# A change to a kernel

A Trainium2 kernel in raw Bass. Each change is traced through the code before it is run; then its result is given, and at the end why.

## The inputs

From the reference program:

~~~python
D_MODEL = 1024
BATCH = 1
SEQ = 512
DEPTH = 1
DEC_BATCH = 1
DEC_SEQ = 32
PAST_LEN = 256
CHUNK = 64
EPS = 1e-6
MLA_HEADS = 8
Q_LORA = 256
KV_LORA = 128
NOPE_DIM = 64
ROPE_DIM = 32
V_DIM = 64
ROPE_THETA = 10000.0
QBLK = 128
GLA_HEADS = 4
GLA_DK = 128
GLA_DV = 256
GATE_RANK = 16
GATE_TEMP = 16.0
GLA_BLOCK = 16
N_GROUPS = 4
EXPERTS_PER_GROUP = 8
N_EXPERTS = 32
TOP_K = 2
EXPERT_FF = 512
ROUTE_BLOCK = 128
IN_SPLITS = (Q_LORA, KV_LORA, ROPE_DIM, GLA_HEADS * GLA_DK, GLA_HEADS * GLA_DK, GLA_HEADS * GLA_DV, GATE_RANK, GLA_HEADS * GLA_DV, D_MODEL, D_MODEL)
IN_COLS = Q_LORA + KV_LORA + ROPE_DIM + 2 * GLA_HEADS * GLA_DK + 2 * GLA_HEADS * GLA_DV + GATE_RANK + 2 * D_MODEL
kernel_name = "streaming_mla_gla_hier_moe"
~~~

## The kernel

This version passes the check below. Parts that the changes do not touch are left out, as marked.

~~~python
from contextlib import ExitStack
import numpy as np
import concourse.bass as bass
from concourse import mybir
ALU = mybir.AluOpType
ACT = mybir.ActivationFunctionType
AX = mybir.AxisListType
F32 = mybir.dt.float32
F32R = mybir.dt.float32r
BF16 = mybir.dt.bfloat16
U32 = mybir.dt.uint32
I32 = mybir.dt.int32
P = 128
D = 1024
SEQ, DEC, PAST = 512, 32, 256
TOK = SEQ + DEC
HALF = TOK // 2
NT = 5
# ... lines 19 to 21 left out
HEADS, Q_LORA, KV_LORA, NOPE, ROPE, VD = 8, 256, 128, 64, 32, 64
QK = NOPE + ROPE
ATT_SCALE = float(1.0 / np.sqrt(QK))
GH, DK, DV, RANK = 4, 128, 256, 16
# ... lines 26 to 30 left out
NBLK = NE + NOVER
PAIRS = NE // 2
NSETS = 3
# ... lines 34 to 44 left out
CONST_AT = {}
# ... lines 46 to 52 left out
def shape_constants():
    c = np.zeros((P, NCONST), np.float32)
    def put(name, a):
        at, n = CONST_AT[name]
# ... lines 57 to 72 left out
    put("base", np.arange(NE) * float(SLOTS))
    put("steps", np.arange(1, 9) * float(SLOTS))
# ... lines 75 to 80 left out
    put("blk_start", np.arange(1, NBLK) * float(SLOTS))
    put("tok_p", (r[:, None] + 1) * valid)
    put("tok_i", np.arange(NT) * float(P) * valid)
    put("half", (r[:, None] >= SLOTS) - 4.0)
    return c
EARLY_GR = 4
# ... lines 87 to 101 stand in the diff
WT = weight_tiles()
# ... lines 103 to 123 stand in the diff
LAST_OUT = {}
for _o, (_k, _j, _w) in enumerate(OUT):
    if _w is not None:
# ... lines 127 to 133 stand in the diff
    return DEC, SEQ, SEQ, PAST + DEC
def split_columns(n):
    return 4 * P if WT[n][0] == "wa" else D
class Steps:
    def __init__(self, eng, sem):
        self.eng, self.sem, self.n = eng, sem, 0
# ... lines 140 to 144 left out
def hT_high(nc, act, i, hTf_ready, hT_hi, hT_f, hT_hi_ready):
    act.wait_ge(hTf_ready, i + 1)
    nc.scalar.copy(hT_hi[:, :, i * P:i * P + ROWS[i]], hT_f[i][:, :, 0:ROWS[i]]).then_inc(hT_hi_ready, 1)
# ... lines 148 to 162 left out
def _build(nc, t, ctx):
    def sem(name):
        return ctx.enter_context(nc.semaphore(name))
    def flat(name):
        return t[name].rearrange("a b c -> (a b) c")
    BASE = 16512
    class Region:
        def __init__(self, at):
            self.at = at
        def __call__(self, name, shape, dt=F32, after=None):
            n = 1
            for s in shape[1:]:
                n *= s
            size = n * mybir.dt.size(dt)
            h = nc.alloc_sbuf_tensor_at(name, shape, dt, offset=self.at)
            self.at += (size + 31) // 32 * 32
            return h
    R = Region(BASE)
    X = R("x_rows", [P, NT, D])
    cst = R("cst", [P, NCONST])
    mean256 = R("mean256", [P, P])
    mean128 = R("mean128", [P, P])
    ones = R("ones", [P, P])
    eps_col = R("eps_col", [P, 1])
    qlow = R("qlow", [1, P], BF16)
    khigh = R("khigh", [1, P], BF16)
    g_mix = R("g_mix", [P, KD])
    g_q = R("g_q", [P, 2])
    g_kv = R("g_kv", [P, 1])
# ... lines 192 to 197 stand in the diff
    w_g2 = R("w_g2", [RANK + 1, GH * DK])
    st_x = R("st_x", [P, 6, NT])
    meta = R("meta", [1, NOVER + 1], I32)
    G1 = R("gather_at", [P, NBLK])
    S1 = R("scatter_at", [P, NBLK])
    gidx = R("gidx", [P, 1], U32)
    sidx = [R(f"sidx{n}", [P, 1], U32) for n in range(2)]
    gate = R("gate", [P, 2, NT])
    RING = R.at
    raw = [R(f"raw{n}", [P, D]) for n in range(NRAW)]
    whi = [R(f"whi{n}", [P, D], F32R) for n in range(NHIGH)]
    wlo = [R(f"wlo{n}", [P, D], F32R) for n in range(NSPLIT)]
    HT = R.at
    hT_hi = R("hT_hi", [P, KD, TOK], F32R)
    hT_lo = R("hT_lo", [P, KD, TOK], F32R)
    ARENA = R.at
    LAST = 229344
    A = Region(ARENA)
    oa_hi = A("oa_hi", [P, 4, TOK], F32R)
    oa_lo = A("oa_lo", [P, 4, TOK], F32R)
    glr = A("glr", [RANK + 1, TOK])
    AFTER_OA = A.at
    w_kv = A("w_kv", [P, D])
    ckvA = A("ckvA", [P, KEYS])
    kpeA = A("kpeA", [P, KEYS])
    VALUES = A.at
    V = A("V", [P, 7, HEADS * VD])
# ... lines 225 to 234 stand in the diff
    kr = A("kr", [P, TOK])
# ... lines 236 to 241 stand in the diff
    cqs = Q_("cqs", [P, 2, TOK])
    rq = Q_("rq", [P, TOK])
    S_ = Region(SM)
# ... lines 245 to 284 stand in the diff
    E_ = Region(YT)
# ... lines 286 to 292 stand in the diff
    K_ = Region(RING)
    xsb = K_("xsb", [P, D])
# ... lines 295 to 298 left out
    W_ = Region(K_.at)
    parts = [W_(f"we{n}", [P, 4096]) for n in range(3 * NSETS)]
    we = [parts[1:4], parts[4:7], [parts[0], parts[7], parts[8]]]
    PART = 16384
    assert K_.at + PART >= HT and K_.at + 6 * PART <= YT and K_.at + 7 * PART <= MG and W_.at >= F_.at
    RT = W_.at
    M_ = Region(RING + 4096)
# ... lines 306 to 313 left out
    vacant = M_("vacant", [P, NBLK])
    assert M_.at <= K_.at
    Z_ = Region(K_.at + PART)
    zc = [Z_(f"zc{n}", [P, 2, D]) for n in range(NT)]
    zo = [Z_(f"zo{n}", [P, D]) for n in range(NT)]
    def con(name, rows=P):
        at, n = CONST_AT[name]
        return cst[0:rows, at:at + n]
    proj = ctx.enter_context(nc.psum_tensor("proj", [P, 2, 2, 512], F32))
    bank = ctx.enter_context(nc.psum_tensor("bank", [P, 4, 512], F32))
    rows = nc.dram_tensor("token_rows", (TOK, D), F32, kind="Internal").ap()
    ys = nc.dram_tensor("expert_out", (4 * TOK, FF), F32, kind="Internal").ap()
# ... lines 326 to 334 left out
    proj_read = [sem(f"proj_read{n}") for n in range(2)]
# ... lines 336 to 354 left out
    proj_done = sem("proj_done")
# ... lines 356 to 360 left out
    q_ready = sem("q_ready")
    cache_T = sem("cache_T")
# ... lines 363 to 392 left out
    S_ready = sem("S_ready")
# ... lines 394 to 399 left out
    mg_ready = sem("mg_ready")
# ... lines 401 to 446 left out
    y_ready = sem("y_ready")
    y_last = sem("y_last")
# ... lines 449 to 454 stand in the diff
    consts_set = sem("consts_set")
    act_seq, dve_seq = sem("act_seq"), sem("dve_seq")
    def chunk_views(L, c):
# ... lines 458 to 460 left out
        def part(at, n):
            return ex[:, at:at + n]
        late = exq[c % 2]
        return (part(0, n0).rearrange("p (h s l) -> p h s l", h=GH, s=ns),
                part(n0, n1).rearrange("p (h s l) -> p h s l", h=GH, s=ns),
                part(n0 + n1, n1).rearrange("p (h l) -> p h l", h=GH),
                late[:, 0:n1].rearrange("p (h l) -> p h l", h=GH),
                late[:, GH * P:GH * P + GH].rearrange("p (h l) -> p h l", h=GH))
    T_ = Region(RT)
# ... lines 470 to 492 left out
    def _(sp):
        def weight_source(n):
            kind, j = WT[n]
            dst = raw[n % NRAW]
# ... lines 497 to 514 left out
        def load_weights(n):
            if n >= NRAW:
                sp.wait_ge(w_split, n - NRAW + 1)
            for dst, src in weight_source(n):
                sp.dma_start(dst, src).then_inc(w_loaded[n % NRAW], 16)
# ... lines 520 to 531 left out
        for part in range(2):
            sp.dma_start(w_kv[:, part * FF:(part + 1) * FF].rearrange("p (h c) -> p h c", c=NOPE),
                         w_ukv.rearrange("p (h t c) -> p t h c", t=2, c=NOPE)[:, part]).then_inc(kv_loaded, 16)
        sp.dma_start(caches[:, 0, :, :], t["cache_ckv"].rearrange("a b (c p) d -> p (a b c) d", p=P)).then_inc(caches_loaded, 16)
# ... lines 536 to 549 stand in the diff
                sp.dma_start(t["krope_prompt"].rearrange("a b (c p) d -> p (a b c) d", p=P), kbuf[:, 0:4, :]).then_inc(lat_stored, 16)
# ... lines 551 to 564 stand in the diff
            src = w[e:e + 1] if isinstance(e, int) else w[bass.ds(e, 1)]
            sp.dma_start(we[s][part][:, :], src.rearrange("o p n -> (o p) n")).then_inc(we_loaded[s][part], 16)
        sp.wait_ge(proj_done, OUT_INDEX["wb", 7] + 1)
# ... lines 568 to 573 stand in the diff
            sp.wait_ge(h2_ready, i + 1)
            sp.dma_start(rows[i * P:i * P + ROWS[i], :], h2[0:ROWS[i], i, :]).then_inc(rows_stored, 16)
# ... lines 576 to 596 left out
        with sp.If(n_more > 0):
            with sp.Fori(0, NOVER) as b:
                with sp.If(b < n_more):
                    e = sp.value_load(meta[0:1, bass.ds(b, 1)], min_val=0, max_val=NE - 1)
                    sp.wait_ge(more_free, b + 1)
                    for part in range(3):
                        w = (w_eg, w_eu, w_ed)[part]
                        sp.dma_start(we[0][part][:, :], w[bass.ds(e, 1)].rearrange("o p n -> (o p) n")).then_inc(more_w, 16)
# ... lines 605 to 609 left out
        for i in range(NT):
# ... lines 611 to 614 left out
            dst = flat("y_prompt")[i * P:(i + 1) * P, :] if i < 4 else flat("y_sample")
            sp.dma_start(dst, zo[i][0:ROWS[i], :]).then_inc(y_stored, 16)
        sp.wait_ge(y_stored, 16 * NT)
        sp.wait_ge(S_stored, 32)
        sp.wait_ge(lat_stored, 64)
    @block.gpsimd
    def _(pool):
        def split(n):
            c = split_columns(n)
            pool.wait_ge(w_high, n + 1)
            if n >= NSPLIT:
                pool.wait_ge(proj_done, LAST_OUT[n - NSPLIT] + 1)
# ... lines 627 to 632 left out
        def low_output(h):
            two = slice(2 * h, 2 * h + 2)
            pool.wait_ge(ob_high, h + 1)
            nc.gpsimd.tensor_tensor(ob_lo[:, two, :], gqk[:, two, :], ob_hi[:, two, :].bitcast(F32),
                                    ALU.subtract).then_inc(ob_ready, 1)
        def gate_output(h):
# ... lines 639 to 646 stand in the diff
                gate_output(h)
            for h in low_outputs_after.get(WT[n], ()):
# ... lines 649 to 662 left out
        for c in range(2):
            nc.gpsimd.tensor_tensor(q_i[:, c * NT:(c + 1) * NT, :], is_blk[:, c * NT:(c + 1) * NT, :],
                                    con("tok_i").unsqueeze(2).to_broadcast([P, NT, NBLK]), ALU.mult)
# ... lines 666 to 691 left out
                    pool.wait_ge(more_stored, b * 16 + 16)
                    pool.sem_inc(more_free, 1)
# ... lines 694 to 699 stand in the diff
            nc.gpsimd.tensor_tensor(zo[i][0:r, :], zo[i][0:r, :], g_fin[0:r, :], ALU.mult).then_inc(y_ready, 1)
    @block.tensor
    def _(pe):
        ident = con("ident")
        emitted = [0]
        def take(kind, j):
            o = emitted[0]
            assert OUT[o][:2] == (kind, j), (OUT[o], kind, j)
            emitted[0] += 1
            if o >= 2:
                pe.wait_ge(proj_read[o % 2], o // 2)
            return o, o % 2
        def add_x(slot, j):
            for i in range(NT):
                r = ROWS[i]
                for half in range(2):
                    a, b = max(i * P, half * HALF), min(i * P + r, (half + 1) * HALF)
                    if a < b:
# ... lines 718 to 731 stand in the diff
                    pe.wait_ge(ob_ready, k // 2 + 1)
                at = (k * 4 + j % 4) * P if kind == "uq" else k * P
                for half in range(2):
                    mm = pe.matmul(proj[:, slot, half, 0:HALF], w[:, at:at + P], r[:, k, half * HALF:(half + 1) * HALF],
# ... lines 736 to 742 stand in the diff
            pe.wait_ge(xn_ready, i + 1)
            if i >= 2:
                pe.wait_ge(hTf_ready, i - 1)
            for k in range(KD):
                at = (k % 4) * P
                mm = pe.transpose(bank[:, 2 * (i % 2) + k // 4, at:at + r], xn[i % 2][0:r, k * P:(k + 1) * P], ident[0:r, 0:r])
            mm.then_inc(xT_ready, 1)
        pe.wait_ge(hT_ready, NT)
        product("cq", 0)
        product("cq", 1)
        product("kv", 0)
        product("kr", 0)
        product("gr", 0)
        pe.wait_ge(consts_set, 1)
        pe.wait_ge(hTf_ready, NT)
        pe.wait_ge(proj_read[1], OUT_INDEX["cq", 1] // 2 + 1)
        pe.wait_ge(proj_read[0], OUT_INDEX["cq", 0] // 2 + 1)
# ... lines 760 to 764 left out
        pe.wait_ge(proj_read[0], OUT_INDEX["kv", 0] // 2 + 1)
# ... lines 766 to 774 left out
        mm.then_inc(cache_T, 1)
# ... lines 776 to 783 left out
        pe.transpose(bank[0:DEC, 2, 256:256 + ROPE], kpeA[64:96, SEQ + PAST:KEYS], ident[64:96, 64:96]).then_inc(out_T, 1)
# ... lines 785 to 790 left out
        for b in range(7):
            o, slot = take("V", b)
            r = P if b < 6 else DEC
            pe.matmul(proj[0:r, slot, 0, :], ckvA[:, b * P:b * P + r], w_kv[:, FF:2 * FF], start=True, stop=True)\
                .then_inc(proj_done, 1)
        def keys(hp):
            o, slot = take("K", hp)
            for half in range(2):
                mm = pe.matmul(proj[:, slot, half, 0:KEYS // 2], w_kv[:, hp * P:(hp + 1) * P],
                               ckvA[:, half * (KEYS // 2):(half + 1) * (KEYS // 2)], start=True, stop=True)
            mm.then_inc(proj_done, 1)
        def scores(u):
            hp, i, a = UNITS[u]
            h = 2 * hp + a
            r, q0, k0, n = unit_shape(i)
            if i == 0 and a == 0:
                ko = OUT_INDEX["K", hp]
                pe.wait_ge(proj_read[ko % 2], ko // 2 + 1)
                pe.wait_ge(q_ready, h + 2)
# ... lines 810 to 821 left out
        def turn_probs(u):
            hp, i, a = UNITS[u]
# ... lines 824 to 830 left out
        def pv(u):
            hp, i, a = UNITS[u]
            h = 2 * hp + a
# ... lines 834 to 839 left out
            for b, kr_, vb in blocks:
                mm = pe.matmul(bank[64 * a:64 * a + 64, 3, 0:r],
                               V[0:kr_, vb, h * VD:(h + 1) * VD], probT[u % 2][0:kr_, b * r:(b + 1) * r],
                               start=(b == 0), stop=(b == len(blocks) - 1))
            mm.then_inc(pv_done, 1)
        keys(0)
        keys(1)
        NU = len(UNITS)
# ... lines 848 to 864 stand in the diff
            if c == 4:
                pe.wait_ge(gate_abs, 1)
# ... lines 867 to 871 left out
        def decays(c):
# ... lines 873 to 877 left out
            for h in range(GH):
                mm = pe.matmul(bank[:, cum_bank(c), h * P:h * P + L], la[0:L, c, h * DK:(h + 1) * DK], con("tri16")[0:L, 0:L],
                               start=True, stop=True)
            mm.then_inc(cum_done, 1)
        def turn_values(j):
            o = OUT_INDEX["gv", j]
            pe.wait_ge(proj_read[o % 2], o // 2 + 1)
# ... lines 885 to 900 left out
        for c in range(NT):
# ... lines 902 to 918 left out
            if c >= 1:
                pe.wait_ge(attT_copied, c)
# ... lines 921 to 928 stand in the diff
            if c == 4:
                pe.wait_ge(state_loaded, 16)
                state = S_smp
            elif c:
                pe.wait_ge(S_ready, c)
                state = S_st
            for n in range(8):
                h = n // 2
                out = proj[:, slot, n // 4, (n % 4) * P:(n % 4) * P + L]
# ... lines 938 to 940 left out
            mm.then_inc(proj_done, 1)
            o, slot = take("st", c)
            pe.wait_ge(kdT_copied, c + 1)
            for h in range(GH):
                mm = pe.matmul(proj[:, slot, h // 2, (h % 2) * DV:(h % 2 + 1) * DV], kdT[0:L, h, :],
                               vtok[0:L, c, h * DV:(h + 1) * DV], start=True, stop=True)
            mm.then_inc(proj_done, 1)
        def o_mean(h):
            o, slot = take("om", h)
            pe.wait_ge(osq_ready, h + 1)
            for half in range(2):
                for j in range(2):
# ... lines 953 to 971 stand in the diff
            pe.wait_ge(x_loaded[i], 32)
        pe.wait_ge(w_rt_ready, 1)
# ... lines 974 to 980 left out
        for j in range(8):
            product("wo", j)
# ... lines 983 to 985 left out
        def x2_rows(i):
# ... lines 987 to 991 left out
            else:
                _, slot = take("x2", i)
# ... lines 994 to 1013 left out
        at = bank[:, 3, 0:NBLK]
# ... lines 1015 to 1020 left out
        pe.wait_ge(proj_read[0], len([o for o in range(len(OUT)) if o % 2 == 0]))
        pe.wait_ge(proj_read[1], len([o for o in range(len(OUT)) if o % 2 == 1]))
# ... lines 1023 to 1042 left out
        def pair(it, m):
# ... lines 1044 to 1048 left out
            for s in range(2):
                u = 2 * m + s
                w = we[u % NSETS]
                for part in range(2):
                    pe.wait_ge(we_loaded[u % NSETS][part], it * 32 + 16 * (u // NSETS) + 16)
# ... lines 1054 to 1082 left out
    def _(act):
        step = Steps(act, act_seq)
        need = [0] * NRAW
        def high(n):
# ... lines 1087 to 1089 left out
            nc.scalar.copy(whi[n % NHIGH][:, 0:c], raw[n % NRAW][:, 0:c]).then_inc(w_high, 1)
        def out_of(kind, j):
            o = OUT_INDEX[kind, j]
            act.wait_ge(proj_done, o + 1)
            w = OUT[o][2]
            if w is not None and LAST_OUT[w] == o and w + NHIGH < len(WT):
                high(w + NHIGH)
            return o, proj[:, o % 2, :, 0:HALF]
        def halves(ap):
            return ap.rearrange("p (a b) -> p a b", a=2)
        def root_mean_square(junk, src, out, done):
            step(nc.scalar.activation(junk, src, ACT.Square, accum_out=out))
            step.settle()
            nc.scalar.activation(out, out, ACT.Sqrt, scale=1.0 / D, bias=eps_col[0:out.shape[0], :]).then_inc(done, 1)
# ... lines 1104 to 1116 left out
        def output_gate(j):
            o, ps = out_of("gr", j)
            nc.scalar.activation(halves(grs[:, j, :]), ps, ACT.Silu).then_inc(proj_read[o % 2], 1)
        for j in range(2):
            o, ps = out_of("cq", j)
            nc.scalar.copy(halves(cq[:, j, :]), ps)
            nc.scalar.activation(halves(cqs[:, j, :]), ps, ACT.Square).then_inc(proj_read[o % 2], 1)
        o, ps = out_of("kv", 0)
        nc.scalar.copy(halves(kvr[:, :]), ps)
        nc.scalar.activation(halves(kvs[:, :]), ps, ACT.Square).then_inc(proj_read[o % 2], 1)
        o, ps = out_of("kr", 0)
        act.wait_ge(consts_set, 1)
        nc.scalar.copy(halves(kr[:, :]), ps)
        nc.scalar.copy(halves(glr[0:RANK, :]), ps[0:RANK]).then_inc(proj_read[o % 2], 1)
        act.wait_ge(xn_ready, NT)
        output_gate(0)
        for n, root in enumerate((rq, rk)):
            act.wait_ge(lat_mean, n + 1)
            nc.scalar.activation(halves(root[:, :]), bank[:, 2 * n:2 * n + 2, 0:HALF], ACT.Sqrt, bias=eps_col[:, :]).then_inc(lat_rms, 1)
        for j in range(1, EARLY_GR):
            output_gate(j)
        for h in range(HEADS):
            o, ps = out_of("uq", h)
            nc.scalar.mul(halves(qT[:, h, :]), ps, -ATT_SCALE).then_inc(proj_read[o % 2], 1)
        for b in range(7):
            o, _ = out_of("V", b)
            r = P if b < 6 else DEC
            nc.scalar.copy(V[0:r, b, :], proj[0:r, o % 2, 0, :]).then_inc(proj_read[o % 2], 1)
        def keys(hp):
            o, _ = out_of("K", hp)
            if hp >= 2:
                act.wait_ge(scores_ready, 10 * (hp - 1))
            if hp == 0:
                act.wait_ge(cqn_ready, 1)
            for a in range(2):
                last = nc.scalar.copy(kcat[hp % 2][0:NOPE, a, :].rearrange("p (c k) -> p c k", c=2),
                                      proj[64 * a:64 * a + 64, o % 2, :, 0:KEYS // 2])
            last.then_inc(proj_read[o % 2], 1)
        keys(0)
        keys(1)
        def exps(u):
            hp, i, a = UNITS[u]
# ... lines 1159 to 1164 left out
        def copy_turned(u):
            _, i, _ = UNITS[u]
# ... lines 1167 to 1169 left out
                act.wait_ge(pv_done, u - 1)
            if i < 4:
                nc.scalar.copy(probT[u % 2][:, 0:n], bank[:, 2, 0:n]).then_inc(probT_copied, 1)
# ... lines 1173 to 1195 stand in the diff
            nc.scalar.activation(la[0:L, c, :], bank[0:L, c % 4, :], ACT.Abs).then_inc(gate_abs, 1)
        act.wait_ge(gate_abs, NT)
        for func, scale, bias in ((ACT.Exp, -1.0, 0.0), (ACT.Ln, 1.0, 1.0)):
# ... lines 1199 to 1202 left out
        def copy_decays(c):
# ... lines 1204 to 1209 left out
            nc.scalar.copy(bS[:, :, 0:L], bank[:, cum_bank(c), :].rearrange("p (h l) -> p h l", h=GH)[:, :, 0:L]).then_inc(bS_ready, 1)
        def exponentials(c):
# ... lines 1212 to 1215 left out
            if c >= 2:
                act.wait_ge(S_ready, c - 1)
# ... lines 1218 to 1221 left out
        for j in range(8):
            o, ps = out_of("gv", j)
            if j >= 2:
                act.wait_ge(gvT_done, j - 1)
            nc.scalar.copy(halves(gvT[j % 2][:, :]), ps).then_inc(proj_read[o % 2], 1)
            if j == EARLY_CUM:
# ... lines 1228 to 1233 stand in the diff
                copy_decays(c + 1)
            act.wait_ge(kdT_done, c + 1)
            if c:
                act.wait_ge(proj_done, OUT_INDEX["st", c - 1] + 1)
            nc.scalar.copy(kdT[0:L, :, :], bank[0:L, 3, :].rearrange("p (h l) -> p h l", h=GH)).then_inc(kdT_copied, 1)
            act.wait_ge(attT_done, c + 1)
            nc.scalar.copy(attT[0:L, :, 0:L], bank[0:L, 2, :].rearrange("p (h l) -> p h l", h=GH)[:, :, 0:L])\
# ... lines 1241 to 1248 stand in the diff
        def o_squares(h):
            if h >= 2:
                act.wait_ge(proj_done, OUT_INDEX["om", h - 2] + 1)
            nc.scalar.activation(osq[h % 2][:, :, :], gqk[:, 2 * h:2 * h + 2, :], ACT.Square).then_inc(osq_ready, 1)
        def o_root(h):
            o, ps = out_of("om", h)
            if h >= 2:
                act.wait_ge(og_ready, h - 1)
            nc.scalar.activation(halves(ors[h % 2][:, :]), ps, ACT.Sqrt, bias=eps_col[:, :]).then_inc(proj_read[o % 2], 1)
# ... lines 1258 to 1289 stand in the diff
            out_of("wb", j)
        for j in range(8):
            o, ps = out_of("wo", j)
            nc.scalar.copy(halves(yT[:, j, :]), ps).then_inc(x2T_read, 1)
            act.wait_ge(x2T_read, j + 1)
            act.sem_inc(proj_read[o % 2], 1)
        act.wait_ge(logits_done, 1)
        nc.scalar.copy(halves(lgT[:, :]), bank[0:64, 2:4, 0:HALF]).then_inc(lgT_copied, 1)
# ... lines 1298 to 1304 left out
        nc.scalar.activation(st_x[:, 1, :], st_x[:, 1, :], ACT.Sqrt, scale=1.0 / D, bias=eps_col[:, :]).then_inc(x2_rms, 1)
        act.wait_ge(x2_inv, 1)
        for i in range(NT):
            r = ROWS[i]
            act.wait_ge(x2_ready, i + 1)
            nc.scalar.mul(h2[0:r, i, :], X[0:r, i, :], st_x[0:r, 4, i:i + 1]).then_inc(h2_ready, 1)
# ... lines 1311 to 1314 left out
        def pair(it, m):
            for s in range(2):
                act.wait_ge(up_done, it * (2 * NSETS) + 2 * m + s + 1)
                nc.scalar.activation(hg[0:SLOTS, s, :], proj[0:SLOTS, s, 0, :], ACT.Silu).then_inc(silu_done, 1)
# ... lines 1319 to 1322 left out
        with act.If(n_more > 0):
            with act.Fori(0, NOVER) as b:
                with act.If(b < n_more):
                    act.wait_ge(more_up, b + 1)
                    nc.scalar.activation(hg[0:SLOTS, 0, :], proj[0:SLOTS, 0, 0, :], ACT.Silu).then_inc(more_silu, 1)
        def last_scale(i):
            r = ROWS[i]
            act.wait_ge(comb_inv, i + 1)
            nc.scalar.mul(zo[i][0:r, :], X[0:r, i, :], st_x[0:r, 5, i:i + 1]).then_inc(y_scaled, 1)
# ... lines 1332 to 1338 left out
    def _(dve):
        step = Steps(dve, dve_seq)
        v = nc.vector
        def out_of(kind, j):
            o = OUT_INDEX[kind, j]
            dve.wait_ge(proj_done, o + 1)
            return o, proj[:, o % 2, :, 0:HALF]
        def halves(ap):
            return ap.rearrange("p (a b) -> p a b", a=2)
# ... lines 1348 to 1394 left out
        for dst, c0, n in ((0, 0, SEQ), (SEQ + PAST, SEQ, DEC)):
# ... lines 1396 to 1399 left out
        dve.wait_ge(proj_read[o % 2], o // 2 + 1)
# ... lines 1401 to 1412 left out
        dve.wait_ge(cache_T, 1)
# ... lines 1414 to 1419 left out
        v.tensor_copy(kbuf[0:DEC, 4, :], bank[0:DEC, 2, 256:256 + ROPE]).then_inc(out_copied, 1)
# ... lines 1421 to 1426 left out
        for h in range(HEADS):
            o = OUT_INDEX["uq", h]
            dve.wait_ge(proj_read[o % 2], o // 2 + 1)
            rotate(qT[:, h, :], ((qT[64:96, h, :], 0, TOK),), q_ready)
        def maximum(u):
            hp, i, a = UNITS[u]
# ... lines 1433 to 1435 left out
        def normalise(u):
            hp, i, a = UNITS[u]
# ... lines 1438 to 1443 left out
        def copy_out(w):
            hp, i, _ = UNITS[2 * w]
# ... lines 1446 to 1450 left out
            v.tensor_tensor(oa_lo[:, hp, q0:q0 + r], src, oa_hi[:, hp, q0:q0 + r].bitcast(F32), ALU.subtract).then_inc(oa_done, 1)
# ... lines 1452 to 1467 left out
        def exponents(c):
# ... lines 1469 to 1484 left out
            v.tensor_tensor(exKd, b[:, :, L - 1:L].to_broadcast([P, GH, L]), b, ALU.subtract).then_inc(ex_arg, 1)
# ... lines 1486 to 1506 left out
        def new_state(c):
            _, _, _, _, exD = chunk_views(ROWS[c], c)
            o, _ = out_of("st", c)
            new = proj[:, o % 2, :, :].rearrange("p a (n v) -> p (a n) v", v=DV)
            state = S_smp if c == 4 else S_st
            if c == 0:
                step(v.tensor_copy(state[:, :, :], new))
            else:
                if c == 4:
                    dve.wait_ge(state_loaded, 16)
                for h in range(GH):
                    step(v.scalar_tensor_tensor(state[:, h, :], state[:, h, :], exD[:, h, :], new[:, h, :], ALU.mult, ALU.add))
# ... lines 1519 to 1527 stand in the diff
            if c:
                dve.wait_ge(attT_done, c)
            v.tensor_tensor(att[0:L, :, 0:L], bank[0:L, 1, :].rearrange("p (h l) -> p h l", h=GH)[:, :, 0:L],
# ... lines 1531 to 1536 stand in the diff
            o = OUT_INDEX["om", h]
            r2 = ors[h % 2]
            dve.wait_ge(proj_read[o % 2], o // 2 + 1)
            inverse(r2[:, :], r2[:, :])
            dve.wait_ge(og_gated, h + 1)
            og = gqk[:, 2 * h:2 * h + 2, :]
# ... lines 1543 to 1567 stand in the diff
            v.tensor_tensor(mg_lo[:, j, :], mtmp[:, :], mg_hi[:, j, :].bitcast(F32), ALU.subtract).then_inc(mg_ready, 1)
            dve.wait_ge(mg_ready, j + 1)
        dve.wait_ge(proj_done, OUT_INDEX["wo", 7] + 1)
        step(v.memset(LG[:, :, :], 0.0))
        for i in range(NT):
# ... lines 1573 to 1575 left out
            if i not in (0, 3):
                dve.wait_ge(x2_ready, i + 1)
                dve.sem_inc(proj_read[OUT_INDEX["x2", i] % 2], 1)
# ... lines 1579 to 1583 left out
        for r, a, b in ((P, 0, 4), (DEC, 4, 5)):
            step(v.tensor_tensor(LG[0:r, a:b, :], raw_logits[0:r, a:b], st_x[0:r, 4, a:b].unsqueeze(2).to_broadcast([r, b - a, GROUPS + NE]),
# ... lines 1586 to 1732 left out
        def combine(i):
# ... lines 1734 to 1736 left out
            step(v.scalar_tensor_tensor(xi, zc[i][0:r, 0, :], gate[0:r, 0, i:i + 1], xi, ALU.mult, ALU.add))
            step.settle()
            v.scalar_tensor_tensor(xi, zc[i][0:r, 1, :], gate[0:r, 1, i:i + 1], xi, ALU.mult, ALU.add).then_inc(comb_done, 1)
        combine(0)
        for i in range(NT):
            if i + 1 < NT:
                combine(i + 1)
            dve.wait_ge(comb_rms, i + 1)
# ... lines 1745 to 1750 stand in the diff
       "w_branch_a", "w_branch_b", "w_out", "w_router_group", "b_router_group", "w_router_expert",
       "b_router_expert", "w_exp_gate", "w_exp_up", "w_exp_down", "g_norm_final"]
OUTS = [("y_prompt", (1, SEQ, D)), ("y_sample", (1, DEC, D)), ("ckv_prompt", (1, 1, SEQ, KV_LORA)),
        ("krope_prompt", (1, 1, SEQ, ROPE)), ("gla_prompt", (1, 1, GH, DK, DV)), ("ckv_sample", (1, 1, DEC, KV_LORA)),
        ("krope_sample", (1, 1, DEC, ROPE)), ("gla_sample", (1, 1, GH, DK, DV))]
def kernel(**inputs):
# ... lines 1757 to 1765 left out
    t = {n: nc.dram_tensor(f"in_{n}", a.shape, mybir.dt.from_np(a.dtype), kind="ExternalInput").ap() for n, a in arrays.items()}
    for n, shape in OUTS:
        t[n] = nc.dram_tensor(f"out_{n}", shape, F32, kind="ExternalOutput").ap()
# ... lines 1769 to 1771 left out
~~~

## The check

Each version is built for the chip and then run in the instruction-level simulator with its race detector on. The run must end, and the outputs must be finite and agree with the reference within bounds. A version can fail by a data race, a semaphore race, a deadlock, NaN or inf, wrong values, a read of memory that it has not written, or a refusal by the build. The simulator fills memory that was never written with NaN and refuses most reads of bytes that still belong to an earlier tile.

## Change 1, to the kernel above

~~~diff
--- before.py
+++ after.py
@@ -87,15 +87,23 @@
 EARLY_CUM = 4
 def cum_bank(c):
     return 0 if c else 2 + EARLY_CUM % 2
+ATT_FILL = [("gr", j) for j in range(EARLY_GR, 8)] + [("gq", j) for j in range(4)] + [("gk", j) for j in range(4)]
+PARTS = 3
+def fill_part(u):
+    p = u - 1
+    if 0 <= p < PARTS * len(ATT_FILL):
+        return (*ATT_FILL[p // PARTS], p % PARTS)
+    return None
+CHUNK_FILL = {0: [("ga", 0)], 1: [("wa", 0), ("ga", 1)], 2: [("wa", 1), ("ga", 2)], 3: [("wa", 2), ("ga", 3)]}
+EARLY_A = 6
 def weight_tiles():
     t = [("cq", 0), ("cq", 1), ("kv", 0), ("kr", 0)] + [("gr", j) for j in range(EARLY_GR)] + [("uq", 0), ("uq", 1)]
-    t += [("gq", j) for j in range(4)] + [("gk", j) for j in range(4)] + [("gv", j) for j in range(8)]
-    t += [("gr", j) for j in range(EARLY_GR, 8)]
-    for j in (0, 1):
+    t += ATT_FILL + [("gv", j) for j in range(8)]
+    for j in range(EARLY_A):
         t += [("ga", j), ("wa", j)]
-    for j in (0, 1):
+    for j in range(EARLY_A):
         t += [("gb", j), ("wb", j)]
-    for j in range(2, 8):
+    for j in range(EARLY_A, 8):
         t += [("ga", j), ("wa", j), ("gb", j), ("wb", j)]
     t += [("wo", j) for j in range(8)]
     return t
@@ -103,21 +111,28 @@
 WT_INDEX = {w: n for n, w in enumerate(WT)}
 NRAW, NHIGH, NSPLIT = 3, 3, 2
 NPAIR = HEADS // 2
+UNITS = [(hp, i, a) for hp in range(HEADS // 2) for i in range(NT) for a in range(2)]
+KEYS_AT = {10: 2, 20: 3}
 def outputs():
     o = []
     for n, (k, j) in enumerate(WT):
-        if (k == "gr" and j >= EARLY_GR) or (k, j) in (("ga", 0), ("wa", 0)):
+        if (k, j) in ATT_FILL or k in ("ga", "wa") and j < EARLY_A - 1:
             continue
         o += [(k, 4 * j + m, n) for m in range(4)] if k == "uq" else [(k, j, n)]
         if (k, j) == ("uq", 1):
-            o += [("V", b, None) for b in range(7)] + [("K", hp, None) for hp in range(NPAIR)]
+            o += [("V", b, None) for b in range(7)] + [("K", hp, None) for hp in range(2)]
+            for u in range(len(UNITS)):
+                if u in KEYS_AT:
+                    o.append(("K", KEYS_AT[u], None))
+                part = fill_part(u)
+                if part and part[2] == 0:
+                    o.append((*part[:2], WT_INDEX[part[:2]]))
         if (k, j) == ("gv", 7):
             for c in range(NT):
-                if c < 4:
-                    o.append(("gr", EARLY_GR + c, WT_INDEX["gr", EARLY_GR + c]))
+                o += [(*w, WT_INDEX[w]) for w in CHUNK_FILL.get(c, ())]
                 o += [("og", c, None), ("st", c, None)]
-            o += [("ga", 0, WT_INDEX["ga", 0]), ("om", 0, None), ("om", 1, None), ("wa", 0, WT_INDEX["wa", 0]),
-                  ("om", 2, None), ("om", 3, None)]
+            o += [("wa", 3, WT_INDEX["wa", 3]), ("ga", 4, WT_INDEX["ga", 4]), ("om", 0, None), ("om", 1, None),
+                  ("wa", 4, WT_INDEX["wa", 4]), ("om", 2, None), ("om", 3, None)]
     return o + [("x2", i, None) for i in (1, 2, 4)]
 OUT = outputs()
 OUT_INDEX = {(k, j): n for n, (k, j, _) in enumerate(OUT)}
@@ -127,7 +142,6 @@
         LAST_OUT[_w] = _o
 def n_loads(w):
     return {"kr": 4, "uq": 6}.get(w[0], 1)
-UNITS = [(hp, i, a) for hp in range(HEADS // 2) for i in range(NT) for a in range(2)]
 def unit_shape(i):
     if i < 4:
         return P, i * P, 0, P * (i + 1)
@@ -192,6 +206,7 @@
     g_gla = R("g_gla", [P, 2])
     g_ffn = R("g_ffn", [P, KD])
     g_rows = R("g_rows", [P, KD])
+    G_FIN = R.at
     g_fin = R("g_fin", [P, D])
     w_rt = R("w_rt", [P, KD, 64])
     b_rt = R("b_rt", [P, GROUPS + NE])
@@ -225,10 +240,6 @@
     qT = A("qT", [P, HEADS, TOK])
     KC = A.at
     kcat = [A(f"kcat{n}", [P, 2, KEYS]) for n in range(2)]
-    rtmp = A("rtmp", [P, 2, TOK])
-    caches = A("caches", [P, 2, 2, P])
-    obuf = A("obuf", [P, NT, KV_LORA])
-    kbuf = A("kbuf", [P, NT, ROPE])
     SM = A.at
     cqn_hi = A("cqn_hi", [P, 2, TOK], F32R)
     cqn_lo = A("cqn_lo", [P, 2, TOK], F32R)
@@ -236,6 +247,11 @@
     kvr = A("kvr", [P, TOK])
     kvs = A("kvs", [P, TOK])
     rk = A("rk", [P, TOK])
+    rtmp = A("rtmp", [P, 2, TOK])
+    caches = A("caches", [P, 2, 2, P])
+    obuf = A("obuf", [P, NT, KV_LORA])
+    kbuf = A("kbuf", [P, NT, ROPE])
+    GQK = LAST - 4096 - 8 * TOK * 4
     assert A.at <= LAST - 4096, A.at
     Q_ = Region(KC)
     cq = Q_("cq", [P, 2, TOK])
@@ -245,40 +261,44 @@
     prob = [S_(f"prob{n}", [P, SEQ]) for n in range(3)]
     probT = [S_(f"probT{n}", [P, SEQ]) for n in range(2)]
     stat = S_("stat", [P, 4, len(UNITS)])
+    assert S_.at <= GQK, (S_.at, GQK)
     A0 = Region(VALUES)
     xn = [A0(f"xn{n}", [P, D]) for n in range(2)]
     hT_f = [A0(f"hT_f{n}", [P, KD, P]) for n in range(NT)]
     squares = A0("squares", [P, D])
+    gqk = nc.alloc_sbuf_tensor_at("gqk", [P, 2 * GH, TOK], F32, offset=GQK)
     G = Region(AFTER_OA)
-    OG = G.at
-    gqk = G("gqk", [P, 2 * GH, TOK])
-    AFTER_OG = G.at
     gvT = [G(f"gvT{n}", [P, TOK]) for n in range(2)]
     vtok = G("vtok", [P, NT, GH * DV])
     la = G("la", [P, NT, GH * DK])
     GS = G.at
-    S_st = G("S_st", [P, GH, DV])
     bS = G("bS", [P, GH, P])
     ex = G("ex", [P, GH * 4 * P + 2 * GH * P])
     exq = [G(f"exq{n}", [P, GH * P + GH]) for n in range(2)]
     att = G("att", [P, GH, P])
     kdT = G("kdT", [P, GH, P])
     attT = G("attT", [P, GH, P])
-    assert G.at <= LAST - 4096, G.at
+    AFTER_G = G.at
+    sg0 = G("sg0", [P, TOK])
+    S_st = G("S_st", [P, GH, DV])
+    assert G.at <= GQK, (G.at, GQK)
     S_smp = nc.alloc_sbuf_tensor_at("S_smp", [P, GH, DV], F32, offset=LAST - 4096)
     grs = nc.alloc_sbuf_tensor_at("grs", [P, 8, TOK], F32, offset=BASE)
     G2 = Region(GS)
     lmin = G2("lmin", [P, NT, GH * DK])
-    N_ = Region(AFTER_OG)
-    ob_lo = nc.alloc_sbuf_tensor_at("ob_lo", [P, 8, TOK], F32R, offset=OG)
+    N_ = Region(AFTER_OA)
+    ob_lo = N_("ob_lo", [P, 8, TOK], F32R)
     ob_hi = N_("ob_hi", [P, 8, TOK], F32R)
-    sg = [N_(f"sg{n}", [P, TOK]) for n in range(2)]
+    sg = [sg0, N_("sg1", [P, TOK])]
     mtmp = N_("mtmp", [P, TOK])
-    msum = N_("msum", [P, TOK])
+    late_sums = [N_(f"msum{n}", [P, TOK]) for n in (3, 4, 5)]
+    MG0 = N_.at
     osq = [N_(f"osq{n}", [P, 2, TOK]) for n in range(2)]
-    MG0 = N_.at
-    assert N_.at <= GS
-    ors = [nc.alloc_sbuf_tensor_at(f"ors{n}", [P, TOK], F32, offset=at) for n, at in enumerate((BASE + 8 * TOK * 4, AFTER_OA - TOK * 4))]
+    ors = [N_(f"ors{n}", [P, TOK]) for n in range(2)]
+    assert N_.at <= AFTER_G, (N_.at, AFTER_G)
+    early_sums = [nc.alloc_sbuf_tensor_at(f"msum{n}", [P, TOK], F32, offset=at)
+                  for n, at in enumerate((BASE + 8 * TOK * 4, G_FIN, AFTER_OA - TOK * 4))]
+    msum = early_sums + late_sums + late_sums[0:2]
     MG = (LAST - 2 * 8 * TOK * 4) // 32 * 32
     YT = MG - 8 * TOK * 4
     assert MG >= MG0
@@ -286,7 +306,6 @@
     yT = E_("yT", [P, 8, TOK])
     mg_hi = E_("mg_hi", [P, 8, TOK], F32R)
     mg_lo = E_("mg_lo", [P, 8, TOK], F32R)
-    msum1 = nc.alloc_sbuf_tensor_at("msum1", [P, TOK], F32, offset=E_.at - TOK * 4)
     F_ = Region(MG)
     h2 = F_("h2", [P, NT, D])
     lgT = F_("lgT", [64, TOK])
@@ -449,6 +468,7 @@
     lat_stored = sem("lat_stored")
     const_loaded = sem("const_loaded")
     sides_loaded = sem("sides_loaded")
+    g_fin_loaded = sem("g_fin_loaded")
     kv_loaded = sem("kv_loaded")
     caches_loaded = sem("caches_loaded")
     state_loaded = sem("state_loaded")
@@ -536,14 +556,13 @@
         sp.dma_start(caches[:, 1, :, 64:96], t["cache_krope"].rearrange("a b (c p) d -> p (a b c) d", p=P)).then_inc(caches_loaded, 16)
         sp.dma_start(w_g2[0:RANK, :], flat("w_gate2")).then_inc(sides_loaded, 16)
         sp.dma_start(w_g2[RANK:RANK + 1, :], t["b_gate2"]).then_inc(sides_loaded, 16)
-        sp.dma_start(g_fin[:, :], t["g_norm_final"].rearrange("(a d) -> a d", a=1).to_broadcast([P, D])).then_inc(sides_loaded, 16)
         sp.dma_start(b_rt[:, 0:GROUPS], t["b_router_group"].to_broadcast([P, GROUPS])).then_inc(sides_loaded, 16)
         sp.dma_start(b_rt[:, GROUPS:], t["b_router_expert"].to_broadcast([P, NE])).then_inc(sides_loaded, 16)
         sp.dma_start(w_rt[:, :, 0:GROUPS], flat("w_router_group").rearrange("(k p) c -> p k c", p=P)).then_inc(sides_loaded, 16)
         sp.dma_start(w_rt[:, :, GROUPS:GROUPS + NE], flat("w_router_expert").rearrange("(k p) c -> p k c", p=P)).then_inc(sides_loaded, 16)
         for n in range(NRAW, len(WT)):
             load_weights(n)
-            if n == WT_INDEX["gq", 2]:
+            if n == WT_INDEX["gr", EARLY_GR]:
                 sp.wait_ge(out_copied, 1)
                 sp.dma_start(t["ckv_prompt"].rearrange("a b (c p) d -> p (a b c) d", p=P), obuf[:, 0:4, :]).then_inc(lat_stored, 16)
                 sp.dma_start(t["ckv_sample"].rearrange("a b p d -> (a b p) d"), obuf[0:DEC, 4, :]).then_inc(lat_stored, 16)
@@ -551,14 +570,15 @@
                 sp.dma_start(t["krope_sample"].rearrange("a b p d -> (a b p) d"), kbuf[0:DEC, 4, :]).then_inc(lat_stored, 16)
             if n == WT_INDEX["gv", 5]:
                 sp.dma_start(S_smp[:, :, :], t["state_gla"].rearrange("a b h p v -> p (a b h) v")).then_inc(state_loaded, 16)
-            if n == WT_INDEX["ga", 1]:
+            if n == WT_INDEX["ga", 5]:
                 sp.wait_ge(S_ready, 4)
                 sp.dma_start(t["gla_prompt"].rearrange("a b h p v -> p (a b h) v"), S_st[:, :, :]).then_inc(S_stored, 16)
                 sp.wait_ge(S_ready, 5)
                 sp.dma_start(t["gla_sample"].rearrange("a b h p v -> p (a b h) v"), S_smp[:, :, :]).then_inc(S_stored, 16)
-            if 0 <= n - WT_INDEX["ga", 3] < NT:
-                i = n - WT_INDEX["ga", 3]
+            if 0 <= n - WT_INDEX["ga", 6] < NT:
+                i = n - WT_INDEX["ga", 6]
                 sp.wait_ge(ob_ready, GH)
+                sp.wait_ge(mg_ready, 1)
                 sp.dma_start(X[0:ROWS[i], i, :], x_src(i)).then_inc(x_loaded[i], 16)
         def load_expert(s, part, e):
             w = (w_eg, w_eu, w_ed)[part]
@@ -568,6 +588,7 @@
         sp.wait_ge(mg_ready, 8)
         for s, part in ((0, 0), (0, 1), (0, 2), (1, 0), (1, 1)):
             load_expert(s, part, s)
+        sp.dma_start(g_fin[:, :], t["g_norm_final"].rearrange("(a d) -> a d", a=1).to_broadcast([P, D])).then_inc(g_fin_loaded, 16)
         sp.wait_ge(proj_done, OUT_INDEX["wo", 7] + 1)
         load_expert(2, 0, 2)
         for i in range(NT):
@@ -639,8 +660,8 @@
             two = slice(2 * h, 2 * h + 2)
             pool.wait_ge(osq_ready, h + 1)
             nc.gpsimd.tensor_tensor(gqk[:, two, :], gqk[:, two, :], grs[:, two, :], ALU.mult).then_inc(og_gated, 1)
-        gates_after = {("wa", 0): (0, 1), ("ga", 1): (2, 3)}
-        low_outputs_after = {("ga", 1): (0,), ("wa", 1): (1,), ("gb", 0): (2,), ("wb", 0): (3,)}
+        gates_after = {("wa", 4): (0, 1), ("ga", 5): (2, 3)}
+        low_outputs_after = {("ga", 5): (0,), ("wa", 5): (1,), ("gb", 0): (2,), ("wb", 0): (3,)}
         for n in range(len(WT)):
             split(n)
             for h in gates_after.get(WT[n], ()):
@@ -694,6 +715,7 @@
         for s in range(2):
             pool.wait_ge(ys_stored[s], 16 * PAIRS)
         pool.sem_inc(all_stored, 1)
+        pool.wait_ge(g_fin_loaded, 16)
         for i in range(NT - 1):
             r = ROWS[i]
             pool.wait_ge(y_scaled, i + 1)
@@ -718,14 +740,18 @@
                         pe.matmul(proj[:, slot, half, a - half * HALF:b - half * HALF], X[0:r, i, j * P:(j + 1) * P],
                                   ident[0:r, a - i * P:b - i * P], start=False, stop=False)
         def product(kind, j):
-            o, slot = take(kind, j)
+            taken = take(kind, j)
+            product_part(kind, j, taken, 0, 1)
+        def product_part(kind, j, taken, part, parts):
+            o, slot = taken
             n = OUT[o][2]
             hi, lo = whi[n % NHIGH], wlo[n % NSPLIT]
             nk, rhi, rlo = {"uq": (2, cqn_hi, cqn_lo), "wa": (4, oa_hi, oa_lo), "wb": (8, ob_hi, ob_lo),
                             "wo": (8, mg_hi, mg_lo)}.get(kind, (KD, hT_hi, hT_lo))
             terms = [(k, w, r) for k in range(nk) for w, r in ((hi, rhi), (hi, rlo), (lo, rhi))]
             pe.wait_ge(w_split, n + 1)
-            for m, (k, w, r) in enumerate(terms):
+            size = len(terms) // parts
+            for m, (k, w, r) in list(enumerate(terms))[part * size:(part + 1) * size]:
                 if (kind, j) == ("wo", 0) and m % 3 == 0:
                     pe.wait_ge(mg_ready, k + 1)
                 if (kind, j) == ("wb", 0) and m % 6 == 0:
@@ -736,7 +762,8 @@
                                    start=(m == 0), stop=(m == len(terms) - 1))
                 if kind == "wo" and m == 0:
                     add_x(slot, j)
-            mm.then_inc(proj_done, 1)
+            if part == parts - 1:
+                mm.then_inc(proj_done, 1)
         pe.wait_ge(const_loaded, 112)
         for i in range(NT):
             r = ROWS[i]
@@ -848,17 +875,19 @@
         for u in range(NU + 3):
             if u < NU:
                 scores(u)
-                if u % 10 == 0 and u // 10 in (1, 2):
-                    keys(u // 10 + 1)
+                if u in KEYS_AT:
+                    keys(KEYS_AT[u])
+            fill = fill_part(u)
+            if fill:
+                kind, j, part = fill
+                if part == 0:
+                    filling = take(kind, j)
+                product_part(kind, j, filling, part, PARTS)
             if 2 <= u < NU + 2:
                 turn_probs(u - 2)
             if u >= 3:
                 pv(u - 3)
-        for j in range(4):
-            product("gq", j)
-        for j in range(4):
-            product("gk", j)
-        pe.wait_ge(sides_loaded, 112)
+        pe.wait_ge(sides_loaded, 96)
         pe.wait_ge(oa_done, 20)
         for c in range(NT):
             L = ROWS[c]
@@ -921,8 +950,8 @@
             for h in range(GH):
                 mm = pe.transpose(bank[0:L, 2, h * P:h * P + L], att[0:L, h, 0:L], ident[0:L, 0:L])
             mm.then_inc(attT_done, 1)
-            if c < 4:
-                product("gr", EARLY_GR + c)
+            for kind, j in CHUNK_FILL.get(c, ()):
+                product(kind, j)
             o, slot = take("og", c)
             pe.wait_ge(attT_copied, c + 1)
             state = None
@@ -953,19 +982,19 @@
                     mm = pe.matmul(proj[:, slot, half, 0:HALF], mean256[:, :], osq[h % 2][:, j, half * HALF:(half + 1) * HALF],
                                    start=(j == 0), stop=(j == 1))
             mm.then_inc(proj_done, 1)
-        product("ga", 0)
+        product("wa", 3)
+        product("ga", 4)
         o_mean(0)
         o_mean(1)
-        product("wa", 0)
+        product("wa", 4)
         o_mean(2)
         o_mean(3)
-        product("ga", 1)
-        product("wa", 1)
-        product("gb", 0)
-        product("wb", 0)
-        product("gb", 1)
-        product("wb", 1)
-        for j in range(2, 8):
+        product("ga", 5)
+        product("wa", 5)
+        for j in range(EARLY_A):
+            product("gb", j)
+            product("wb", j)
+        for j in range(EARLY_A, 8):
             for kind in ("ga", "wa", "gb", "wb"):
                 product(kind, j)
         for i in range(NT):
@@ -1173,23 +1202,35 @@
             else:
                 nc.scalar.copy(probT[u % 2][:, 0:2 * DEC], bank[:, 2, 0:2 * DEC])
                 nc.scalar.copy(probT[u % 2][0:DEC, 2 * DEC:3 * DEC], bank[0:DEC, 2, 2 * DEC:3 * DEC]).then_inc(probT_copied, 1)
+        def evict(kind, j):
+            o, ps = out_of(kind, j)
+            if kind == "gr":
+                nc.scalar.copy(halves(grs[:, j, :]), ps).then_inc(proj_read[o % 2], 1)
+            if kind == "gq":
+                if j == 0:
+                    act.wait_ge(lat_stored, 64)
+                    act.wait_ge(q_ready, HEADS + 1)
+                    act.wait_ge(cache_T, 1)
+                nc.scalar.mul(halves(gqk[:, j, :]), ps, float(DK) ** -0.5).then_inc(proj_read[o % 2], 1)
+            if kind == "gk":
+                nc.scalar.copy(halves(gqk[:, 4 + j, :]), ps).then_inc(proj_read[o % 2], 1)
         NU = len(UNITS)
         for u in range(NU + 2):
             if u < NU:
                 exps(u)
-                if u % 10 == 0 and u // 10 in (1, 2):
-                    keys(u // 10 + 1)
+                if u in KEYS_AT:
+                    keys(KEYS_AT[u])
             if u >= 2:
                 copy_turned(u - 2)
+            fill = fill_part(u)
+            if fill and fill[2] == PARTS - 1:
+                evict(*fill[:2])
         act.wait_ge(pv_done, NU)
         act.wait_ge(oa_done, NU // 2)
-        act.wait_ge(lat_stored, 64)
-        for j in range(4):
-            o, ps = out_of("gq", j)
-            nc.scalar.mul(halves(gqk[:, j, :]), ps, float(DK) ** -0.5).then_inc(proj_read[o % 2], 1)
-        for j in range(4):
-            o, ps = out_of("gk", j)
-            nc.scalar.copy(halves(gqk[:, 4 + j, :]), ps).then_inc(proj_read[o % 2], 1)
+        late = grs[:, EARLY_GR:8, :]
+        o = OUT_INDEX["gr", 7]
+        act.wait_ge(proj_read[o % 2], o // 2 + 1)
+        step(nc.scalar.activation(late, late, ACT.Silu))
         for c in range(NT):
             L = ROWS[c]
             act.wait_ge(gate_min, c + 1)
@@ -1228,6 +1269,12 @@
                 copy_decays(0)
             if j == EARLY_CUM + 1:
                 exponentials(0)
+        def gate_value(n, kind, j):
+            o, ps = out_of(kind, j)
+            if j >= 1:
+                u = OUT_INDEX[("wa", "wb")[n], j - 1]
+                act.wait_ge(proj_read[u % 2], u // 2 + 1)
+            nc.scalar.activation(halves(sg[n][:, :]), ps, ACT.Sigmoid).then_inc(proj_read[o % 2], 1)
         for c in range(NT):
             L = ROWS[c]
             if c + 1 < NT:
@@ -1241,8 +1288,11 @@
                 .then_inc(attT_copied, 1)
             if c + 1 < NT:
                 exponentials(c + 1)
-            if c < 4:
-                output_gate(EARLY_GR + c)
+            for kind, j in CHUNK_FILL.get(c, ()):
+                if kind == "ga":
+                    gate_value(0, "ga", j)
+                else:
+                    out_of("wa", j)
             o, _ = out_of("og", c)
             src = proj[:, o % 2, :, :].rearrange("p a (n l) -> p (a n) l", n=4)[:, :, 0:L]
             nc.scalar.copy(gqk[:, :, c * P:c * P + L], src).then_inc(proj_read[o % 2], 1)
@@ -1258,32 +1308,27 @@
         def o_high(h):
             act.wait_ge(og_ready, h + 1)
             nc.scalar.copy(ob_hi[:, 2 * h:2 * h + 2, :], gqk[:, 2 * h:2 * h + 2, :]).then_inc(ob_high, 1)
-        def gate_value(n, kind, j):
-            o, ps = out_of(kind, j)
-            if j >= 1:
-                u = OUT_INDEX[("wa", "wb")[n], j - 1]
-                act.wait_ge(proj_read[u % 2], u // 2 + 1)
-            nc.scalar.activation(halves(sg[n][:, :]), ps, ACT.Sigmoid).then_inc(proj_read[o % 2], 1)
         ogo = OUT_INDEX["og", 4]
         act.wait_ge(proj_read[ogo % 2], ogo // 2 + 1)
+        out_of("wa", 3)
         o_squares(0)
         o_squares(1)
-        gate_value(0, "ga", 0)
+        gate_value(0, "ga", 4)
         o_root(0)
         o_squares(2)
         o_root(1)
         o_squares(3)
-        out_of("wa", 0)
+        out_of("wa", 4)
         o_high(0)
         o_root(2)
         o_high(1)
         o_root(3)
-        gate_value(0, "ga", 1)
+        gate_value(0, "ga", 5)
         o_high(2)
-        out_of("wa", 1)
+        out_of("wa", 5)
         o_high(3)
         for j in range(8):
-            if j >= 2:
+            if j >= EARLY_A:
                 gate_value(0, "ga", j)
                 out_of("wa", j)
             gate_value(1, "gb", j)
@@ -1519,9 +1564,16 @@
             step.settle()
             v.nop().then_inc(S_ready, 1)
             dve.sem_inc(proj_read[o % 2], 1)
-        dve.wait_ge(sides_loaded, 112)
+        dve.wait_ge(sides_loaded, 96)
         v.tensor_tensor(w_rt[:, :, :], w_rt[:, :, :], g_ffn[:, :].unsqueeze(2).to_broadcast([P, KD, 64]), ALU.mult)\
             .then_inc(w_rt_ready, 1)
+        def branch(n, j):
+            g = OUT_INDEX[("ga", "gb")[n], j]
+            dve.wait_ge(proj_read[g % 2], g // 2 + 1)
+            o, ps = out_of(("wa", "wb")[n], j)
+            dst = mtmp if n else msum[j]
+            v.tensor_tensor(halves(dst[:, :]), ps, halves(sg[n][:, :]), ALU.mult).then_inc(proj_read[o % 2], 1)
+            dve.wait_ge(proj_read[o % 2], o // 2 + 1)
         for c in range(NT):
             L = ROWS[c]
             dve.wait_ge(att_done, c + 1)
@@ -1531,6 +1583,9 @@
                             con("causal")[0:L, 0:L].unsqueeze(1).to_broadcast([L, GH, L]), ALU.mult).then_inc(att_masked, 1)
             if c + 1 < NT:
                 exponents(c + 1)
+                for kind, j in CHUNK_FILL.get(c, ()):
+                    if kind == "wa":
+                        branch(0, j)
                 decayed(c + 1)
             new_state(c)
         def normed_output(h):
@@ -1543,25 +1598,19 @@
             for n in range(2):
                 last = v.scalar_tensor_tensor(og[:, n, :], og[:, n, :], g_gla[:, n:n + 1], r2[:, :], ALU.mult, ALU.mult)
             last.then_inc(og_ready, 1)
-        def branch(n, j):
-            g = OUT_INDEX[("ga", "gb")[n], j]
-            dve.wait_ge(proj_read[g % 2], g // 2 + 1)
-            o, ps = out_of(("wa", "wb")[n], j)
-            dst = mtmp if n else msum1 if j == 1 else msum
-            v.tensor_tensor(halves(dst[:, :]), ps, halves(sg[n][:, :]), ALU.mult).then_inc(proj_read[o % 2], 1)
-            dve.wait_ge(proj_read[o % 2], o // 2 + 1)
+        branch(0, 3)
         normed_output(0)
-        branch(0, 0)
+        branch(0, 4)
         normed_output(1)
         normed_output(2)
         normed_output(3)
         dve.wait_ge(S_stored, 32)
-        branch(0, 1)
+        branch(0, 5)
         for j in range(8):
-            if j >= 2:
+            if j >= EARLY_A:
                 branch(0, j)
             branch(1, j)
-            step(v.tensor_tensor(mtmp[:, :], mtmp[:, :], (msum1 if j == 1 else msum)[:, :], ALU.add))
+            step(v.tensor_tensor(mtmp[:, :], mtmp[:, :], msum[j][:, :], ALU.add))
             step.settle()
             step(v.tensor_copy(mg_hi[:, j, :], mtmp[:, :]))
             step.settle()
@@ -1745,6 +1794,7 @@
             v.reciprocal(st_x[0:ROWS[i], 5, i:i + 1], st_x[0:ROWS[i], 2, i:i + 1]).then_inc(comb_inv, 1)
         i, r = NT - 1, ROWS[NT - 1]
         dve.wait_ge(comb_inv, NT)
+        dve.wait_ge(g_fin_loaded, 16)
         v.scalar_tensor_tensor(zo[i][0:r, :], X[0:r, i, :], st_x[0:r, 5, i:i + 1], g_fin[0:r, :], ALU.mult, ALU.mult)\
             .then_inc(y_last, 1)
 INS = ["x_prompt", "x_sample", "cache_ckv", "cache_krope", "state_gla", "w_in", "w_uq", "w_ukv", "w_gate2", "b_gate2",
~~~

### Trace

1. The diff, hunk by hunk.
- `ATT_FILL` and `EARLY_A` reorder the weight tiles `WT`; `PARTS = 3`, `fill_part` and `CHUNK_FILL` place the fills.
- `outputs()` reorders `OUT`, the index that `proj_done` and `proj_read` count. `KEYS_AT` places K2 and K3.
- `G_FIN` marks the address of `g_fin`, whose load moves late under the new semaphore `g_fin_loaded`; `sides_loaded` drops from 112 to 96.
- `rtmp`, `caches`, `obuf` and `kbuf` move behind `rk`. `gqk` goes to `GQK`.
- Regions `G` and `N_` are re-laid: `sg0`, `S_st`, `osq`, `ors` and six `msum` buffers.
- SP: the latent stores, state stores and X reload hang on other tiles, with an added `mg_ready` wait.
- GpSimd: gates and low outputs move to other tiles, and a `g_fin_loaded` wait is added.
- TensorE: products are cut into three parts during attention; fills enter the chunk loop; the tail is reordered.
- ScalarE: `evict`, one late Silu over `grs`, and an earlier `gate_value`.
- VectorE: `branch` is used in the chunk loop, with `msum[j]`.

2. Does `sides_loaded` agree at 96? It loses the one `g_fin` transfer, and 112 - 16 = 96. Both waits, on TensorE and VectorE, were changed. Both readers of `g_fin` wait for `g_fin_loaded` 16.

3. Does `msum[1]`, placed at `G_FIN`, collide with the `g_fin` load? The buffer takes 2176 of 4096 bytes. The load follows `sp.wait_ge(mg_ready, 8)`, and `msum[1]` is last read for j = 1, before `mg_ready` 2. `msum[0]` at BASE+17408 lies in the rows of X. Its last read precedes `mg_ready` 1, which SP now awaits with `sp.wait_ge(mg_ready, 1)`. `msum[6]` and `msum[7]` reuse the buffers of 3 and 4 after those were consumed on the same engine, with settles between.

4. Do the parts of one product agree with the order of `OUT`? `fill_part(u)` uses p = u - 1.
- u = 1 to 3: gr4, parts 0, 1, 2.
- u = 10: p = 9, gr7 part 0. TensorE runs `keys(2)` first, then takes gr7; `outputs()` appends K2 first as well.
- u = 19: p = 18, gq2 part 0. Call its index o.
- u = 20: p = 19, gq2 part 1. `KEYS_AT` has 20, so `outputs()` appends K3 at o+1, and TensorE runs `keys(3)` before part 1.
- u = 21: p = 20, gq2 part 2.
The `take` assertion holds: gq2 was taken at u = 19, K3 at u = 20. The slots differ, o%2 and (o+1)%2.

5. What does `proj_done` count there? Before gq2 it stands at o. Part 0 of gq2 increments nothing, since only `if part == parts - 1: mm.then_inc(proj_done, 1)` does. `keys(3)` ends in `mm.then_inc(proj_done, 1)`, so the counter becomes o+1 with two thirds of gq2 still to come. Part 2 at u = 21 brings o+2. So o+1, which by convention means "gq2 finished", is reached through K3.

6. Who waits for o+1? On ScalarE, u = 20 runs `keys(3)`, whose `out_of` waits for o+2, which includes gq2's last part; `evict("gq", 2)` follows at u = 21. ScalarE therefore reads a finished gq2. Could that longer wait deadlock? TensorE must reach part 2 at u = 21, passing `turn_probs(18)`, `pv(17)` and `scores(21)`. ScalarE has already issued `exps(20)` and `copy_turned(17)` before stopping. Some waits inside those helpers are left out, but the printed order shows no cycle.

7. GpSimd is the other waiter. `split(n)` does `pool.wait_ge(w_high, n + 1)` and then `pool.wait_ge(proj_done, LAST_OUT[n - NSPLIT] + 1)`, with NSPLIT = 2. For n = gk0, the tile two before is gq2 (order gq2, gq3, gk0), so the wait is for o+1. `wlo[n % NSPLIT]` for gk0 is the buffer that gq2 uses.
 Is `w_high` for gk0 late enough to hide this? `high(w + NHIGH)` with NHIGH = 3 issues gk0 from `out_of("gq", 1)`. gq1 covers p = 15 to 17, so its evict is at u = 18. That can be done well before ScalarE stops in `keys(3)` and does not depend on gq2's end. The earlier `split(gq3)` needs only gq1 finished.
 So GpSimd can begin writing `wlo` for gk0 as soon as K3's matmul completes.

8. Does TensorE still read that buffer? Each term list has `(hi, rhi), (hi, rlo), (lo, rhi)` for 8 values of k: 24 terms, 8 per part. Part 1 covers m = 8 to 15, with `lo` at m = 8, 11 and 14. Part 2 covers m = 16 to 23, with `lo` at 17, 20 and 23. These `matmul` instructions read `wlo[gq2 % 2]` after K3's increment. No printed wait holds GpSimd until they finish, and TensorE waits on nothing from GpSimd except `w_split` n+1 for gq2, met long before. Lines 627 to 632, the rest of `split`, are left out; the printed guard for this reuse is the `proj_done` wait. The engines are independent and ordered only by semaphores, as the Trainium skill's architecture page states. The write and the reads are unordered: a data race in SBUF.

9. Next, `osq`. From AFTER_OA, in bytes: gvT 4352, vtok to 24832, la to 35072, bS to 37120, ex to 49408, exq0 to 51488, exq1 to 53568, att to 55616. In `N_`: ob_lo and ob_hi to 34816, sg1 to 36992, mtmp to 39168, three sums to 45696, osq0 to 50048, osq1 to 54400. For c = 4, `exD` is at byte 2048 of exq0, 51456 to 51472, inside osq1.
 Does anything order `o_squares(1)` after `new_state(4)`, which reads `exD`? ScalarE has waited for `out_of("wa", 3)`. Taking wa3 requires the read of og4, two outputs earlier; st4's read is demanded only by ga4. `o_squares` waits on `proj_done` only for h >= 2. `exponentials(4)` waited for `S_ready` 3. SP's `S_ready` 5 wait stands after the load of ga5, the last one that `out_of("wa", 3)` needs. This is a second unordered pair, later in the run.

10. The remaining places, briefly. `ors[0]` is written after ga4, which needs st4's read, so it is ordered. `gqk` over `rtmp`, `caches`, `obuf` and `kbuf` is guarded by `lat_stored` 64, `q_ready` HEADS+1 and `cache_T`. `sg[0]` is rewritten only after the previous `wa` read, through `proj_read`. `mtmp` and the sums over `ex` follow wa3's `proj_done`, after TensorE's last use of chunk 4's operands.

11. Weighing: the `wlo` overwrite during attention is met first, since K3's increment stands in for gq2's on every schedule. It could also spoil values, but the race detector should report the unordered GpSimd write against the TensorE reads before any output is compared. The `osq1` pair is a second fault of the same class. `proj_done` has one incrementing engine in program order, so this is more a data race than a semaphore race. The forecast is a data race.

Verdict before the run: it fails with a data race (chance of passing: 4 in 100).

### Result

The version deadlocked.

~~~text
DeadlockException: Deadlock detected!
simulate(): machine quiescent with 24 timeline(s) still parked — deadlock:
  core 0 I-2084: parked on SemWait { wait: SyncWait { sync_type: semaphore, id: 161, ant_name: Some("probT_copied"), wait_mode: sem_ge_imm, wait_value: Some(15), wait_reg: None }, receive_overhead_ns: 29 }
  core 0 I-294: parked on SemWait { wait: SyncWait { sync_type: semaphore, id: 143, ant_name: Some("w_split"), wait_mode: sem_ge_imm, wait_value: Some(18), wait_reg: None }, receive_overhead_ns: 0 }
  core 0 I-6107: parked on SemWait { wait: SyncWait { sync_type: semaphore, id: 150, ant_name: Some("q_ready"), wait_mode: sem_ge_imm, wait_value: Some(9), wait_reg: None }, receive_overhead_ns: 4 }
  core 0 I-667: parked on SemWait { wait: SyncWait { sync_type: semaphore, id: 144, ant_name: Some("proj_done"), wait_mode: sem_ge_imm, wait_value: Some(32), wait_reg: None }, receive_overhead_ns: 35 }
  core 0 I-7038: parked on SemWait { wait: SyncWait { sync_type: semaphore, id: 158, ant_name: Some("exp_done"), wait_mode: sem_ge_imm, wait_value: Some(17), wait_reg: None }, receive_overhead_ns: 7 }
[cut]
~~~

## Trying a fix

The printed lines fit ScalarE in `evict("gq", 0)` at u = 15, waiting for `q_ready` 9; the list is cut. Eight head rotations likely raise it once each, since `scores` needs h + 2 for heads h, h + 1. `HEADS + 1` is unreachable. Unit 16 never starts on ScalarE: `probT_copied` 15 stops TensorE's `pv(14)`, `exp_done` 17 likely VectorE. `proj_done` 32 is GpSimd splitting gq3 and `w_split` 18 is SP loading tile 20. The guard must ask for `HEADS`. Steps 5 to 8 and 9 hold: K3 belongs at u = 22, a product boundary, and osq1 needs `S_ready` 5. One overlap more: `sg0`, at AFTER_OA + 59712, lies inside `mg_hi`, so ga6 and ga7 would overwrite finished columns. They get a buffer at `MG0`, over spent `osq0`, below `MG`.

~~~diff
--- before.py
+++ after.py
@@ -113,5 +113,5 @@
 NPAIR = HEADS // 2
 UNITS = [(hp, i, a) for hp in range(HEADS // 2) for i in range(NT) for a in range(2)]
-KEYS_AT = {10: 2, 20: 3}
+KEYS_AT = {10: 2, 22: 3}
 def outputs():
     o = []
@@ -302,5 +302,7 @@
     MG = (LAST - 2 * 8 * TOK * 4) // 32 * 32
     YT = MG - 8 * TOK * 4
-    assert MG >= MG0
+    assert MG >= MG0 + TOK * 4
+    sg_late = nc.alloc_sbuf_tensor_at("sg_late", [P, TOK], F32, offset=MG0)
+    branch_gates = [[sg[0]] * EARLY_A + [sg_late] * (8 - EARLY_A), [sg[1]] * 8]
     E_ = Region(YT)
     yT = E_("yT", [P, 8, TOK])
@@ -1210,5 +1212,5 @@
                 if j == 0:
                     act.wait_ge(lat_stored, 64)
-                    act.wait_ge(q_ready, HEADS + 1)
+                    act.wait_ge(q_ready, HEADS)
                     act.wait_ge(cache_T, 1)
                 nc.scalar.mul(halves(gqk[:, j, :]), ps, float(DK) ** -0.5).then_inc(proj_read[o % 2], 1)
@@ -1275,5 +1277,5 @@
                 u = OUT_INDEX[("wa", "wb")[n], j - 1]
                 act.wait_ge(proj_read[u % 2], u // 2 + 1)
-            nc.scalar.activation(halves(sg[n][:, :]), ps, ACT.Sigmoid).then_inc(proj_read[o % 2], 1)
+            nc.scalar.activation(halves(branch_gates[n][j][:, :]), ps, ACT.Sigmoid).then_inc(proj_read[o % 2], 1)
         for c in range(NT):
             L = ROWS[c]
@@ -1313,4 +1315,5 @@
         out_of("wa", 3)
         o_squares(0)
+        act.wait_ge(S_ready, NT)
         o_squares(1)
         gate_value(0, "ga", 4)
@@ -1573,5 +1576,5 @@
             o, ps = out_of(("wa", "wb")[n], j)
             dst = mtmp if n else msum[j]
-            v.tensor_tensor(halves(dst[:, :]), ps, halves(sg[n][:, :]), ALU.mult).then_inc(proj_read[o % 2], 1)
+            v.tensor_tensor(halves(dst[:, :]), ps, halves(branch_gates[n][j][:, :]), ALU.mult).then_inc(proj_read[o % 2], 1)
             dve.wait_ge(proj_read[o % 2], o // 2 + 1)
         for c in range(NT):
~~~

`q_ready` 8 is reached before VectorE starts the units, so ScalarE proceeds. K3 at u = 22 follows gq2's last part and precedes gq3, as K2 precedes gr7, and is ready well before u = 30. `S_ready` reaches 5 without any later ScalarE work. `sg_late` ends at AFTER_OA + 47872, below `MG`, and ga6 finishes after the last read of `osq0`. The remaining risk is another overlap or an ordering in left-out helpers that the deadlock hid; a pass is more likely than not. Chance of passing: 77 in 100.

The patched version passed the check.

The pass shows the deadlock gone and the patched order accepted; no hunk was run alone, and it was not run on a chip. The patch cures the fault and keeps the overlap of attention and fills; `o_squares(1)` now waits for all of `new_state(4)`. The try's "stops TensorE's `pv(14)`" is a guess at left-out lines: at u = 17 `turn_probs(15)` comes first and may hold that wait. No other place to mend shows.

## Why change 1 failed

The rule comes from the code: a wait for a count needs that many increments, none of them behind the wait itself. Before the change no such wait stood here: the gq products followed the attention loop, and ScalarE wrote `gqk` after `act.wait_ge(oa_done, NU // 2)`, past every rotation. The eighth rotation is the last, so a wait for `HEADS` still guards `gqk` over `rtmp`. A chip would hang too (not run); the Trainium skill's page on debugging hangs lists unsatisfiable semaphore waits as a cause.

The trace in hindsight. Step 10 went wrong: it closed `gqk` as guarded by "`q_ready` HEADS+1" without counting increments. Step 6 asked about deadlock only at u = 20, but ScalarE stops at u = 15, so the events of steps 5 to 8 are never reached. Step 11 therefore ranked wrongly.

The `wlo` race of steps 5 to 8 is sound by the printed lines, but no run shows it. In the patched version K3 comes after gq2's last part at u = 21 and before gq3's first part. The `osq1` pair of step 9 was likewise never reached by a run, and the patched version orders it through `act.wait_ge(S_ready, NT)`.

Step 10 also checked `sg[0]` only against its own reads, and not its bytes against `mg_hi`, which is being filled when ga6 and ga7 are written. No run shows that overlap either; `sg_late` removes it.

To carry over. When a change adds a wait on an existing counting semaphore, count its increments over the whole run, check that none of those it needs stands behind the wait itself, and compare the threshold with the other waits on it before accepting the wait as a guard.
